# A change to a kernel

A Trainium2 kernel in Tile. Each change is traced through the code before it is run; then its result is given, and at the end why.

## The inputs

From the reference program:

~~~python
D_MODEL = 1024
BATCH = 1
SEQ = 1024
DEPTH = 1
CHUNK = 64
MIX_W = D_MODEL
FOX_W = MIX_W // 2
LRU_W = MIX_W - FOX_W
FOX_HEADS = 8
FOX_HD = FOX_W // FOX_HEADS
LRU_BLOCKS = 8
LRU_BW = LRU_W // LRU_BLOCKS
LRU_C = 8.0
CONV_K = 4
D_FF = 4 * D_MODEL
Q_BLOCK = 128
LN_EPS = 1e-5
DN_ALPHA = (2.0 * DEPTH) ** 0.25
DN_BETA = (8.0 * DEPTH) ** -0.25
Q_OFF = 0
K_OFF = Q_OFF + FOX_W
V_OFF = K_OFF + FOX_W
LX_OFF = V_OFF + FOX_W
LG_OFF = LX_OFF + LRU_W
FG_OFF = LG_OFF + LRU_W
IN_COLS = FG_OFF + FOX_HEADS
kernel_name = "fox_rglru_macaron_deepnorm_block"
_drawn_inputs = setup_inputs
def setup_inputs(seed: int = 0) -> dict:
    key = jax.random.key(seed)
    ks = iter(jax.random.split(key, 32))
    f32 = jnp.float32
    def nrm(shape, scale):
        return jax.random.normal(next(ks), shape, f32) * scale
    d_in, d_ff = D_MODEL ** -0.5, D_FF ** -0.5
    x = jax.random.normal(next(ks), (BATCH, SEQ, D_MODEL), f32)
    w_in = nrm((DEPTH, D_MODEL, IN_COLS), d_in)
    w_in = w_in.at[:, :, V_OFF:V_OFF + FOX_W].multiply(DN_BETA)
    a0 = jax.random.uniform(next(ks), (DEPTH, LRU_W), f32, 0.9, 0.999)
    p = a0 ** (1.0 / LRU_C)
    lru_lambda = jnp.log(p) - jnp.log1p(-p)
    return {
        "x": x,
        "ffn1_w_gate": nrm((DEPTH, D_MODEL, D_FF), d_in),
        "ffn1_w_up": nrm((DEPTH, D_MODEL, D_FF), d_in),
        "ffn1_w_down": nrm((DEPTH, D_FF, D_MODEL), d_ff * DN_BETA),
        "ln1_g": 1.0 + nrm((DEPTH, D_MODEL), 0.02),
        "ln1_b": nrm((DEPTH, D_MODEL), 0.02),
        "w_in": w_in,
        "b_forget": 3.0 + nrm((DEPTH, FOX_HEADS), 0.1),
        "conv_w": nrm((DEPTH, CONV_K, LRU_W), CONV_K ** -0.5),
        "conv_b": nrm((DEPTH, LRU_W), 0.02),
        "rg_wa": nrm((DEPTH, LRU_BLOCKS, LRU_BW, LRU_BW), LRU_BW ** -0.5),
        "rg_ba": nrm((DEPTH, LRU_BLOCKS, LRU_BW), 0.02),
        "rg_wx": nrm((DEPTH, LRU_BLOCKS, LRU_BW, LRU_BW), LRU_BW ** -0.5),
        "rg_bx": nrm((DEPTH, LRU_BLOCKS, LRU_BW), 0.02),
        "lru_lambda": lru_lambda,
        "w_out": nrm((DEPTH, MIX_W, D_MODEL), (MIX_W ** -0.5) * DN_BETA),
        "ln2_g": 1.0 + nrm((DEPTH, D_MODEL), 0.02),
        "ln2_b": nrm((DEPTH, D_MODEL), 0.02),
        "ffn2_w_gate": nrm((DEPTH, D_MODEL, D_FF), d_in),
        "ffn2_w_up": nrm((DEPTH, D_MODEL, D_FF), d_in),
        "ffn2_w_down": nrm((DEPTH, D_FF, D_MODEL), d_ff * DN_BETA),
        "ln3_g": 1.0 + nrm((DEPTH, D_MODEL), 0.02),
        "ln3_b": nrm((DEPTH, D_MODEL), 0.02),
    }
def setup_inputs(seed=0):
    import zlib
    import numpy as np
    out = dict(_drawn_inputs(seed))
    spreads = {}
    factors = {'ln1_g': 2.671,
     'b_forget': 64.0,
     'rg_ba': 30.05,
     'rg_bx': 28.697,
     'ln2_g': 2.831,
     'ln2_b': 2.847,
     'ln3_g': 7.538,
     'ln3_b': 7.769}
    for name, (base, spread) in spreads.items():
        noise = np.random.default_rng([zlib.crc32(name.encode()), seed]).standard_normal(out[name].shape)
        drawn = base * np.exp(spread * noise) if base else spread * noise
        out[name] = __import__('jax').numpy.asarray(drawn.astype(out[name].dtype))
    for name, factor in factors.items():
        out[name] = (out[name] * factor).astype(out[name].dtype)
    return out
~~~

## The kernel

This version passes the check below. Parts that the changes do not touch are left out, as marked.

~~~python
import math
from contextlib import ExitStack, contextmanager
import concourse.bass as bass
import concourse.tile as tile
from concourse import mybir
from concourse._compat import with_exitstack
from concourse.masks import make_identity
F32 = mybir.dt.float32
F32R = mybir.dt.float32r
I32 = mybir.dt.int32
AF = mybir.ActivationFunctionType
ALU = mybir.AluOpType
PSUM = bass.MemoryType.PSUM
DRAM = bass.MemoryType.DRAM
P = 128
D = 1024
T = 1024
FF = 4096
KT = D // P
NT = T // P
H = 512
FOX = 512
HEADS = 8
Q_OFF, K_OFF, V_OFF, LX_OFF, LG_OFF, FG_OFF = 0, 512, 1024, 1536, 2048, 2560
ALPHA = 2.0 ** 0.25
EPS = 1e-5
VW = 256 + 2 * HEADS
PRODUCTS = {
    1: (4, ("11", "22", ALU.add), ((0, 0, 1), (1, 1, 1))),
    2: (5, ("11", None, None), ((1, 0, 1), (1, 1, -1))),
    3: (0, ("12", "22", ALU.subtract), ((0, 1, 1), (1, 1, 1))),
    4: (3, ("21", "11", ALU.subtract), ((0, 0, 1), (1, 0, 1))),
    5: (6, ("22", None, None), ((0, 0, -1), (0, 1, 1))),
    6: (1, ("11", "12", ALU.add), ((1, 1, 1),)),
    7: (2, ("21", "22", ALU.add), ((0, 0, 1),)),
}
GELU_C = math.sqrt(2.0 / math.pi)
LINE = 64
EDGE = 40
def f32(ap):
    return ap.bitcast(F32)
class Block:
    def __init__(self, ctx, tc):
        self.tc, self.nc, self.ctx = tc, tc.nc, ctx
        self.n = 0
        self.A, self.xT = {}, {}
        def pool(name, bufs=1, **kw):
            return ctx.enter_context(tc.tile_pool(name=name, bufs=bufs, **kw))
        self.edge = pool("edge", side="right")
        self.edge.tile([P, EDGE], F32, name="edge")
        self.const = pool("const")
        self.rawp = pool("rawp", 2)
        self.rowp = pool("rowp", NT)
        self.small = pool("small", 4)
        self.dram = pool("scr", 1, space=DRAM)
        nc = self.nc
        self.ident = self.const.tile([P, P], F32, name="ident")
        make_identity(nc, self.ident)
        self.eps = self.const.tile([P, 1], F32, name="eps")
        nc.vector.memset(self.eps, EPS)
    @contextmanager
    def pool(self, name, bufs=1, **kw):
        with self.tc.tile_pool(name=self.nm(name), bufs=bufs, reuse_waits="tile", **kw) as p:
            yield p
    @contextmanager
    def banks(self):
        with self.pool("bank", 6, space=PSUM) as ps, self.pool("sum", 2, space=PSUM) as xs:
            self.sum_bank = lambda: xs.tile([P, H], F32, tag="x", name=self.nm("x"))
            yield lambda: ps.tile([P, H], F32, tag="b", name=self.nm("b"))
    def fetch(self, dst, src):
        if self.fetched is None:
            self.fetched = self.nc.sync.dma_start(dst, src)
        else:
            with self.tc.issue_after(self.fetched.ins):
                self.fetched = self.nc.sync.dma_start(dst, src)
    def row(self):
        return self.rowp.tile([P, D], F32, tag="row", name=self.nm("row"))
    def open_acc(self, src, half):
        if half == 0:
            self.acc = [self.row() for _ in range(NT)]
        for i in range(4 * half, 4 * half + 4):
            self.fetch(self.acc[i], src[i * P:(i + 1) * P, :])
            self.scale_acc(i)
    def scale_acc(self, i):
        self.nc.scalar.activation(self.acc[i], self.acc[i], AF.Copy, scale=ALPHA)
    @contextmanager
    def psum(self):
        with self.pool("psS", 2, space=PSUM) as self.psS, self.pool("psA", 4, space=PSUM) as self.psA:
            yield
    def nm(self, s):
        self.n += 1
        return f"{s}_{self.n}"
    def s_tile(self):
        return self.psS.tile([P, 2, H], F32, tag="s", name=self.nm("s"))
    def s_banks(self):
        s = self.s_tile()
        return iter([s[:, 0, :], s[:, 1, :]]).__next__
    def a_tile(self):
        return self.psA.tile([P, H], F32, tag="a", name=self.nm("a"))
    def raw(self, shape):
        return self.rawp.tile(shape, F32, tag="raw", name=self.nm("raw"))
    def split(self, src, shape, pool, tag):
        nc = self.nc
        hi = pool.tile(shape, F32R, tag=tag, name=self.nm("hi"))
        lo = pool.tile(shape, F32R, tag=tag, name=self.nm("lo"))
        nc.scalar.copy(hi, src)
        nc.vector.tensor_tensor(lo, src, f32(hi), ALU.subtract)
        return hi, lo
    def split_ws(self, src, k):
        hi, lo = (self.wsp.tile([P, 4 * VW], F32R, tag="ws", name=self.nm("w"))[:, 0:D].rearrange("p (k c) -> p k c", k=k) for _ in range(2))
        self.nc.scalar.copy(hi, src)
        self.nc.vector.tensor_tensor(lo, src, f32(hi), ALU.subtract)
        return hi, lo
    def mm3(self, out, lhs, rhs, first, last, goes_on=False):
        mm = self.nc.tensor.matmul
        (ah, al), (bh, bl) = lhs, rhs
        mm(out, ah, bh, start=first, stop=False, skip_group_check=goes_on)
        mm(out, ah, bl, start=False, stop=False, skip_group_check=goes_on)
        return mm(out, al, bh, start=False, stop=last, skip_group_check=goes_on)
    def open_xT(self, pool, half):
        self.xT[half] = [[pool.tile([P, 4, H], F32R, tag=f"w{2 * n + l}", name=self.nm("xT")) for l in range(2)] for n in range(2)]
    def x_parts(self, half, k):
        return tuple(t[:, k % 4, :] for t in self.xT[half][k // 4])
    def to_xT(self, i, in_s):
        nc = self.nc
        cols = slice((i % 4) * P, (i % 4 + 1) * P)
        bank = self.s_banks() if in_s else self.a_tile
        for half in range(2):
            xh, xl = (t[:, :, cols] for t in self.xT[i // 4][half])
            pt = self.transposed(self.acc[i], half, bank)
            nc.scalar.copy(xh, pt)
            self.mark = nc.vector.tensor_tensor(xl, pt, f32(xh), ALU.subtract)
        self.scale_acc(i)
    def load_gb(self, g, b, gb):
        for t, v in zip(gb, (g, b)):
            self.fetch(t, bass.AP(tensor=v.tensor, offset=v.offset, ap=[[0, P], [1, D]]))
        self.nc.gpsimd.tensor_scalar(gb[0], gb[0], -1.0, 1.0, op0=ALU.mult, op1=ALU.mult)
        self.gb = gb
    def layer_norm(self, i):
        nc, v, gb = self.nc, self.nc.vector, self.gb
        a = self.acc[i]
        st = self.small.tile([P, 2, 6], F32, tag="st", name=self.nm("st"))
        for j in range(2):
            v.bn_stats(st[:, j, :], a[:, j * H:(j + 1) * H])
        s = self.small.tile([P, 8], F32, tag="ln", name=self.nm("ln"))
# ... lines 146 to 154 left out
    def project(self, out, w, half, wsl=slice(0, P)):
        for k in range(KT):
            self.mm3(out, (w[0][:, k, wsl], w[1][:, k, wsl]), self.x_parts(half, k), k == 0, k == KT - 1)
    def down_tile(self, i, f_tiles, scale, halves=(0, 1)):
        ts = slice(i * P, (i + 1) * P)
        for d in halves:
            ds = slice(d * H, (d + 1) * H)
            pa = self.a_tile()
            for n, (h, w) in enumerate(f_tiles):
                self.mm3(pa, tuple(v[:, ts] for v in h), tuple(v[:, ds] for v in w), n == 0, n == len(f_tiles) - 1)
            self.nc.vector.scalar_tensor_tensor(self.acc[i][:, ds], pa, scale, self.acc[i][:, ds], op0=ALU.mult, op1=ALU.add)
    def open_blocks(self, pool, names):
        for n in names:
            t = tuple(pool.tile([P, KT if n == "1" else 4, H], F32R, name=self.nm("A" + n)) for _ in range(2))
            if n == "1":
                self.A["11"] = tuple(v[:, 0:4, :] for v in t)
                self.A["12"] = tuple(v[:, 4:KT, :] for v in t)
            else:
                self.A[n] = t
    def transposed(self, rows, half, bank):
        pt = bank()
        for k in range(4):
            c = (4 * half + k) * P
            self.nc.tensor.transpose(pt[:, k * P:(k + 1) * P], rows[:, c:c + P], self.ident)
        return pt.rearrange("p (k t) -> p k t", t=P)
    def block_parts(self, name, j, src):
        hi, lo = (t[:, :, j * P:(j + 1) * P] for t in self.A[name])
        self.nc.scalar.copy(hi, src)
        self.nc.vector.tensor_tensor(lo, src, f32(hi), ALU.subtract)
    def block_1(self, j, half, rows, bank):
        self.block_parts(("11", "12")[half], j, self.transposed(rows, half, bank))
    def blocks_2(self, rows, bank, t21, s):
        nc, v = self.nc, self.nc.vector
        r1, r2 = rows[0:4], rows[4:NT]
        for j in range(4):
            nc.scalar.copy(t21[j], self.transposed(r2[j], 0, bank))
            a22 = self.transposed(r2[j], 1, bank)
            v.tensor_tensor(s[j], a22, t21[j], ALU.add)
            self.block_parts("s1", j, s[j])
            self.block_parts("22", j, a22)
        yield
        a11 = []
        for j in range(4):
            a11.append(self.transposed(r1[j], 0, bank))
            v.tensor_tensor(s[j], s[j], a11[j], ALU.subtract)
            self.block_parts("s2", j, s[j])
            yield
        for j in range(4):
            v.tensor_tensor(t21[j], a11[j], t21[j], ALU.subtract)
            self.block_parts("s3", j, t21[j])
            yield
        for j in range(4):
            a12 = self.transposed(r1[j], 1, bank)
            v.tensor_tensor(s[j], a12, s[j], ALU.subtract)
            self.block_parts("s4", j, s[j])
            yield
    def gu_views(self, *ws):
        return [w.rearrange("(k p) f -> p k f", p=P) for w in ws]
    def first_raws(self, *ws):
        raws = [self.raw([P, KT, 2 * P]) for _ in ws]
        def load(half):
            ks = slice(4 * half, 4 * half + 4)
            for r, w in zip(raws, self.gu_views(*ws)):
                self.nc.sync.dma_start(r[:, ks, :], w[:, ks, 0:2 * P])
        return raws, load
    def gate_up(self, wg, wu, h_d, rows, bank, tp, wsp, raws, later=(), aside=None):
        nc, v = self.nc, self.nc.vector
        A = self.A
        def block(dt=F32):
            return wsp.tile([P, 4, P], dt, tag="ws", name=self.nm("ws"))
        def two_blocks():
            return block(F32R), block(F32R)
        def parts(src, to=None):
            hi, lo = to or two_blocks()
            nc.scalar.copy(hi, src)
            v.tensor_tensor(lo, src, f32(hi), ALU.subtract)
            return hi, lo
        def less(x, y):
            t = tp.tile([P, 4, P], F32, tag="t", name=self.nm("t"))
            v.tensor_tensor(t, x, y, ALU.subtract)
            return t
        def quarters(r):
            return r[:, 0:4, 0:P], r[:, 0:4, P:], r[:, 4:KT, 0:P], r[:, 4:KT, P:]
        def weights(pair, view, w):
# ... lines 239 to 242 left out
            w["21"] = parts(b21)
            t1 = less(b12, b11)
            t2 = less(b22, t1)
            w["t2"] = parts(t2)
            w["t1"] = parts(t1)
            w["t3"] = parts(less(b22, b12))
            w["22"] = parts(b22)
            w["t4"] = parts(less(b21, t2))
        def first_pair(gate, up):
            both = gate, up
            b = [quarters(r) for r in raws]
            homes = {n: [two_blocks() for _ in both] for n in ("11", "21")}
            t21, s = ([block() for _ in range(4)] for _ in range(2))
            blocks = self.blocks_2(rows, bank, t21, s)
            t = {}
            def fill(m, n, src):
                k = both.index(m)
                m.w[n] = parts(src, homes[n][k] if n in homes else None)
            for m, q in zip(both, b):
                fill(m, "11", q[0])
            gate.one()
            up.one()
            for m, q in zip(both, b):
                t["1", m] = less(q[1], q[0])
                fill(m, "t1", t["1", m])
            if later:
                with self.tc.issue_after(up.mark.ins):
                    later[0]()
            for m, q in zip(both, b):
                fill(m, "21", q[2])
            if later:
                gate.two()
                up.two()
            for m, q in zip(both, b):
                t["2", m] = less(q[3], t["1", m])
            next(blocks)
            if later:
                later[1]()
            else:
                gate.two()
                up.two()
            for m in both:
                m.five()
                next(blocks)
                next(blocks)
            for m, q in zip(both, b):
                fill(m, "t4", less(q[2], t["2", m]))
                m.four_alone()
                if m is gate:
                    for _ in range(4):
                        next(blocks)
            for m in both:
                fill(m, "t2", t["2", m])
                m.six_five()
                next(blocks)
                next(blocks)
            for m, q in zip(both, b):
                fill(m, "t3", less(q[3], q[1]))
                m.seven_four()
            for m, q in zip(both, b):
                fill(m, "22", q[3])
                m.three_alone()
        class Matrix:
            def __init__(m, rows, s1, u, s5):
                m.w, m.s1, m.u, m.s5 = {}, s1, u, s5
                m.c = [r[:, k * H:(k + 1) * H] for k in range(2) for r in rows]
            def product(m, n, a, x=None):
                new = x is None
                if new:
                    x = bank()
                for k in range(4):
                    self.mm3(x, tuple(t[:, k, :] for t in m.w[n]), tuple(t[:, k, :] for t in A[a]), new and k == 0, k == 3, not new)
                return x
            def one(m):
                m.sum = self.sum_bank()
                for k in range(4):
                    m.mark = self.mm3(m.sum, tuple(t[:, k, :] for t in m.w["11"]), tuple(t[:, k, :] for t in A["11"]), k == 0, k == 3)
                nc.scalar.copy(m.s1, m.sum)
            def two(m):
                v.tensor_tensor(m.c[0], m.product("21", "12"), m.s1, ALU.add)
            def six(m):
                nc.scalar.copy(m.u, m.product("t2", "s2", m.sum))
            def five(m):
                m.z = m.product("t1", "s1")
                nc.scalar.copy(m.s5, m.z)
            def seven(m):
                v.tensor_tensor(m.c[3], m.product("t3", "s3", m.sum), m.s5, ALU.add)
            def three(m):
                v.tensor_tensor(m.c[1], m.product("22", "s4", m.z), m.u, ALU.add)
            def four(m):
                nc.scalar.copy(m.c[2], m.product("t4", "22", m.sum))
            def four_alone(m):
                nc.scalar.copy(m.c[2], m.product("t4", "22"))
            def six_five(m):
                m.six()
                v.tensor_tensor(m.c[1], m.u, m.s5, ALU.add)
            def seven_four(m):
                m.seven()
                v.tensor_tensor(m.c[2], m.c[2], m.sum, ALU.add)
            def three_alone(m):
                v.tensor_tensor(m.c[1], m.product("22", "s4"), m.c[1], ALU.add)
        def silu(g):
            for t in g:
                nc.scalar.activation(t, t, AF.Silu)
        def halves(r):
            return r[:, 0:H], r[:, H:]
        pending = None
        for pair in range(FF // P // 2):
            if pair == 0:
                g0, h0, first, fifth, uu, g1, h1, u = (self.row() for _ in range(8))
                homes = list(zip(halves(first), halves(uu), halves(fifth)))
                gate, up = Matrix((g0, g1), *homes[0]), Matrix((h0, h1), *homes[1])
            else:
                g0, g1, uu, h0, h1, u = (self.row() for _ in range(6))
                gate, up = (Matrix(r, r[1][:, 0:H], x, r[0][:, H:]) for r, x in zip(((g0, g1), (h0, h1)), halves(uu)))
            def finish(pair=pair, g=(g0, g1), h=(h0, h1), u=u):
                for x, y in zip(h, g):
                    v.tensor_tensor(x, x, y, ALU.mult)
                (a11, a21), (a12, a22) = (halves(x) for x in h)
                s5 = g[0][:, 0:H]
                v.tensor_tensor(u[:, 0:H], a11, a22, ALU.add)
                v.tensor_tensor(u[:, H:], a21, a22, ALU.add)
                v.tensor_tensor(s5, a11, a12, ALU.add)
                v.tensor_tensor(a21, a21, a11, ALU.subtract)
                v.tensor_tensor(a12, a12, a22, ALU.subtract)
                d = h_d[pair // 4][:, pair % 4].rearrange("r p t -> p r t")
                for n, t in enumerate((*h, u)):
                    nc.gpsimd.dma_start(d[:, 2 * n:2 * n + 2], t.rearrange("p (r t) -> p r t", r=2))
                return nc.gpsimd.dma_start(d[:, 6], s5)
            def end(pair=pair, finish=finish):
                store = finish()
                if aside is not None and pair == 2:
                    with self.tc.issue_after(store.ins):
                        aside()
            if pair == 0:
                first_pair(gate, up)
                silu((g0, g1))
                end()
                continue
            for m, view in zip((gate, up), self.gu_views(wg, wu)):
                weights(pair, view, m.w)
            for m in (gate, up):
                m.one()
                if pending:
                    pending()
                for step in ("two", "six", "five", "seven", "three"):
                    getattr(m, step)()
                def pending(m=m, gate=gate, g=(g0, g1), end=end, last=pair == FF // P // 2 - 1):
                    m.four()
                    if m is gate:
                        silu(g)
                    elif not last:
                        end()
        pending()
        return finish
    def down_ffn(self, wd, h_d, ln, order, vp, wp, finish, src, hooks, tail, after=None):
        nc, v = self.nc, self.nc.vector
        NQ, last = FF // P // 8, len(order) - 1
        wd_v = wd.rearrange("(q two p) d -> two p q d", two=2, p=P)
        with self.pool("dn_gb") as gp, self.pool("dn_b") as bp, self.pool("dn_t", 2) as tp:
            places = {"11": bp, "22": vp, "21": wp, "12": wp}
            blocks, raws, banks = {}, {}, {}
            self.fetched = None
            def load(slot):
                if slot >= NQ * len(order):
                    return
                n, q = divmod(slot, NQ)
                idx, (b, c, _), _ = PRODUCTS[order[n]]
                raws[slot] = self.raw([P, 4, H])
                self.fetch(raws[slot], h_d[q][idx].rearrange("f p t -> p f t"))
                for name in (b, c):
                    if name and (name, q) not in blocks:
                        t = blocks[name, q] = places[name].tile([P, 4, H], F32, tag=f"w{q}", name=self.nm("wd"))
                        j = int(name[1]) - 1
                        self.fetch(t, wd_v[int(name[0]) - 1][:, 4 * q:4 * q + 4, j * H:(j + 1) * H])
            def parts(src, home):
                if home:
                    t = home[0].tile([P, 4, H], F32R, tag=home[1], name=self.nm("ws"))
                    hi, lo = t[:, 0:2, :], t[:, 2:4, :]
                else:
                    hi, lo = (self.wsp.tile([P, 4 * VW], F32R, tag="ws", name=self.nm("ws"))[:, 0:2 * H]
                              .rearrange("p (k c) -> p k c", k=2) for _ in range(2))
                nc.scalar.copy(hi, src)
                self.mark = v.tensor_tensor(lo, src, f32(hi), ALU.subtract)
                return [(hi[:, k, :], lo[:, k, :]) for k in range(2)]
            def operands(n, f):
                q, j = divmod(f, 4)
                k = (f - 4 * NQ + tail) // 2 if n == last else -1
                homes = [(p, f"w{k}") if 0 <= k < 4 else None for p in (vp, wp)]
                b, c, op = PRODUCTS[order[n]][1]
                x = parts(raws[NQ * n + q][:, j:j + 2, :], homes[0])
                y = blocks[b, q][:, j:j + 2, :]
                if c:
                    t = tp.tile([P, 2, H], F32, tag="t", name=self.nm("t"))
                    v.tensor_tensor(t, y, blocks[c, q][:, j:j + 2, :], op)
                    y = t
                return list(zip(x, parts(y, homes[1])))
            def product(n, f, t, x, y):
                self.mm3(banks[n][t], tuple(p[:, t * P:(t + 1) * P] for p in x), y, f == 0, f == 4 * NQ - 1)
            def add(n, t, m, j, sign):
                a = self.acc[4 * m + t][:, j * H:(j + 1) * H]
                v.scalar_tensor_tensor(a, banks[n][t], 0.5 * sign, a, op0=ALU.mult, op1=ALU.add)
            def adds(n, t):
                return [lambda c=c: add(n, t, *c) for c in PRODUCTS[order[n]][2]]
            def norm(i):
                self.layer_norm(i)
            def rest():
                with self.tc.issue_after(self.mark.ins):
                    finish()
            def open_gb():
                self.load_gb(*ln, [gp.tile([P, D], F32, name=self.nm("gb")) for _ in range(2)])
            tasks = {(0, 3): [rest], (1, 0): [lambda: self.open_acc(src, 0)], (2, 0): [lambda: self.open_acc(src, 1)], (3, 8): [open_gb]}
            for n in range(last):
                for t in range(4):
                    tasks[n + 1, (9 if n < 2 else 2) + t] = adds(n, t)
            for (n, f), g in hooks(norm).items():
                tasks.setdefault((n, f), []).extend(g)
            for slot in range(2):
                load(slot)
            for n in range(len(order)):
                if n % 2 == 0:
                    banks[n] = [self.a_tile() for _ in range(4)]
                else:
                    s = [self.s_tile() for _ in range(2)]
                    banks[n] = [s[t // 2][:, t % 2, :] for t in range(4)]
                held = []
                for f in range(4 * NQ):
                    if f % 2 == 0:
                        two = operands(n, f)
                    held.append((f, *two[f % 2]))
                    if n < last or f < 4 * NQ - tail:
                        for t in range(4):
                            product(n, f, t, *held[-1][1:])
                        held = []
                    for g in tasks.get((n, f), []):
# ... lines 478 to 490 left out
    def log1p_exp_neg_abs(self, pool, x, shape):
        nc = self.nc
        e, z, z2, s = (pool.tile(shape, F32, name=self.nm("lp")) for _ in range(4))
# ... lines 494 to 505 left out
    def mixer_consts(self, conv_w, conv_b, wa, ba, wx, bx, lam, b_forget, w_in):
        nc, c = self.nc, self.const
        self.cw = c.tile([P, 4, 4], F32, name="cw")
        for k in range(4):
            nc.gpsimd.dma_start(self.cw[:, :, k], conv_w[k].rearrange("(c p) -> p c", p=P))
        vecs = []
        for nme, v in (("cb", conv_b), ("hba", ba.rearrange("b j -> (b j)")), ("hbx", bx.rearrange("b j -> (b j)")), ("lam", lam)):
            t = c.tile([P, 4], F32, name=nme)
            nc.gpsimd.dma_start(t, v.rearrange("(c p) -> p c", p=P))
            vecs.append(t)
        self.cb, self.hba, self.hbx, lam_t = vecs
        for t in (self.hba, self.hbx):
            nc.vector.tensor_scalar(t, t, 0.5, None, op0=ALU.mult)
        self.sp2 = c.tile([P, 4], F32, name="sp2")
        self.spm4 = c.tile([P, 4], F32, name="spm4")
        l1p = self.log1p_exp_neg_abs(c, lam_t, [P, 4])
        nc.vector.tensor_scalar(lam_t, lam_t, -1.0, 0.0, op0=ALU.mult, op1=ALU.max)
        nc.vector.tensor_tensor(l1p, l1p, lam_t, ALU.add)
        nc.vector.tensor_scalar(self.sp2, l1p, 2.0, None, op0=ALU.mult)
        nc.vector.tensor_scalar(self.spm4, l1p, -4.0, None, op0=ALU.mult)
        self.gate_src = [w.rearrange("(c two) i j -> two c i j", two=2) for w in (wa, wx)]
        self.gate_raw = c.tile([P, 2, P], F32, name="gate_raw")
        nc.gpsimd.memset(self.gate_raw, 0.0)
        self.bf = c.tile([P, HEADS], F32, name="bf")
        nc.gpsimd.dma_start(self.bf, bass.AP(tensor=b_forget.tensor, offset=b_forget.offset, ap=[[0, P], [1, HEADS]]))
        wr = c.tile([P, KT, HEADS], F32, name="wfr")
        nc.gpsimd.dma_start(wr, w_in.rearrange("(k p) f -> p k f", p=P)[:, :, FG_OFF:FG_OFF + HEADS])
        self.fgz = c.tile([P, HEADS, NT], F32, name="fgz")
        self.wf = wr
        self.tri = c.tile([P, P], F32, name="tri")
        self.ones = c.tile([P, P], F32, name="ones")
        nc.gpsimd.memset(self.ones, 1.0)
        nc.gpsimd.affine_select(self.tri, self.ones, pattern=[[1, P]], compare_op=ALU.is_ge, fill=0.0, base=0, channel_multiplier=-1)
    def gate_w(self, c, tp):
        raw = self.gate_raw
        for n, src in enumerate(self.gate_src):
            for b in range(2):
                self.nc.gpsimd.dma_start(raw[b * 64:(b + 1) * 64, n, b * 64:(b + 1) * 64], src[b, c])
        return self.split(raw, [P, 2, P], tp, "gw")
    def lru(self, c, half, s, tp, mix, state, between):
        nc, v = self.nc, self.nc.vector
        def tmp(tag, shape=(P, H), dt=F32):
            return tp.tile(list(shape), dt, tag=tag, name=self.nm(tag))
        zx = tp.tile([P, H + LINE], F32, tag="zx", name=self.nm("zx"))[:, 0:H + 3]
# ... lines 550 to 554 left out
        if half == 0:
            state["z"] = self.small.tile([P, 3], F32, tag="zc", name=self.nm("zc"))
# ... lines 557 to 590 left out
        if half == 0:
            state["h"] = self.small.tile([P, 1], F32, tag="hc", name=self.nm("hc"))
# ... lines 593 to 597 left out
    def forget(self):
# ... lines 599 to 615 left out
        self.cum_d = self.dram.tile([HEADS, T], F32, name="cum_d")
        nc.sync.dma_start(self.cum_d.rearrange("h (i t) -> (h i) t", t=P), ct)
    def columns(self, w_in, *offs):
        r = self.raw([P, 2, KT, P])
        for n, off in enumerate(offs):
            self.nc.sync.dma_start(r[:, n], w_in.rearrange("(k p) f -> p k f", p=P)[:, :, off:off + P])
        return [self.split_ws(r[:, n], KT) for n in range(2)]
    def mixer_in(self, w_in, lw, qw, later):
        nc = self.nc
        wv = w_in.rearrange("(k p) f -> p k f", p=P)
        self.q_d, self.k_d = (self.dram.tile([HEADS // 2, 2, P, T], F32, name=f"{n}_d") for n in "qk")
        self.v_d = self.dram.tile([HEADS, T, P], F32, name="v_d")
        self.mix_lru = []
        with self.tc.tile_pool(name="lru_t", bufs=1, reuse_waits="tile") as tp, \
                self.tc.tile_pool(name="lru_g", bufs=4, reuse_waits="tile") as gp, \
                self.tc.tile_pool(name="ev", bufs=3, reuse_waits="tile") as ev:
            def lru_half(c, half):
                s = self.s_tile()
                self.project(s[:, 0, :], lw[0], half)
                self.project(s[:, 1, :], lw[1], half)
                for g in later[:2]:
                    g()
                self.lru(c, half, s, tp, mix, state, lambda: qk_half(c, half))
            def qk_half(c, half):
# ... lines 640 to 646 left out
                for n, (scale, dst) in enumerate(zip((-0.125, 1.0), (self.q_d, self.k_d))):
                    hl = [ev.tile([P, H], F32R, tag="ev", name=self.nm("ev")) for _ in range(2)]
# ... lines 649 to 652 left out
            def v_tile(i):
# ... lines 654 to 666 left out
                hl = ev.tile([P, 4, 2, 64], F32R, tag="ev", name=self.nm("evv"))
# ... lines 668 to 674 left out
            for c in range(4):
                mix = tuple(self.hp.tile([P, T], F32R, tag="h", name=self.nm("mix")) for _ in range(2))
# ... lines 677 to 693 left out
                for g in range(2):
                    ks = slice(4 * g, 4 * g + 4)
                    hi, lo = (self.wsp.tile([P, 4, VW], F32R, tag="ws", name=self.nm("wv")) for _ in range(2))
# ... lines 697 to 707 left out
    def out_w(self, w_out, row0):
        wv = w_out.rearrange("(f p) d -> p f d", p=P)
        for c in range(2):
            r = self.raw([P, 2, D])
            f0 = row0 // P + 2 * c
            self.nc.sync.dma_start(r, wv[:, f0:f0 + 2, :])
            for j in range(2):
                yield tuple(t[:, 0, :] for t in self.split_ws(r[:, j:j + 1, :], 1))
    def attention(self, w_out, mixp, ln, normed):
# ... lines 717 to 719 left out
        with self.pool("att_p", 3) as pp, self.pool("att_t", 1) as tp, self.pool("att_pt", 6) as ptp, self.pool("att_qk", 2, side="right") as qkp:
            def load(h):
                cum = qkp.tile([P, T], F32, tag="cum", name=self.nm("cum"))
                q, kh, kl = (qkp.tile([P, T], F32R, tag=t, name=self.nm(t)) for t in ("q", "kh", "kl"))
                vt = qkp.tile([P, NT, P], F32R, tag="v", name=self.nm("v"))
# ... lines 725 to 734 left out
            def probs(h, i):
# ... lines 736 to 745 left out
                p = pp.tile([P, T], F32, tag="p", name=self.nm("p"))
                nc.gpsimd.affine_select(cum[:, ts], cum[:, ts], pattern=[[-1, P]], compare_op=ALU.is_ge, fill=1e30, base=0, channel_multiplier=1)
                m = self.small.tile([P, 4], F32, tag="m", name=self.nm("m"))
# ... lines 749 to 753 left out
            def to_pT(h, i, p):
                if i % 2:
                    pts[h, i // 2] = [tuple(ptp.tile([P, 4, 256], F32R, tag="pt", name=self.nm("pt")) for _ in range(2))
# ... lines 757 to 789 left out
            mix_d = [self.dram.tile([2, P, T], F32, name=f"mix{c}_d") for c in range(3)]
# ... lines 791 to 794 left out
            MIXES = 46, 48, 52
            fill = [(i, d) for i in range(NT) for d in range(2)]
            AHEAD = 3
            heads[0] = load(0)
            def out_tile():
                i, d = tiles.pop(0)
                self.down_tile(i, list(zip(mix + [mixes[3]], w_fox)), 1.0, (d,))
                if d:
                    self.layer_norm(i)
                    normed(i)
            for n in range(len(units) + AHEAD + 1):
                if n < len(units):
# ... lines 807 to 809 left out
                    if i == NT - 1:
                        if h % 2 == 0:
                            outs[h // 2] = tp.tile([P, T], F32, tag="o", name=self.nm("o"))
                        else:
                            mixes[h // 2] = tuple(mixp.tile([P, T], F32R, tag="h", name=self.nm("mix")) for _ in range(2))
# ... lines 815 to 817 left out
                if 0 <= n - AHEAD - 1 < len(units):
                    h, i = units[n - AHEAD - 1]
                    if i % 2 == 0:
                        values(h, i // 2)
                        if h == HEADS - 1:
                            tiles += [(i + 1, 0), (i + 1, 1), (i, 0), (i, 1)]
                if fill and (n < 2 or n % 8 in (2, 3, 4)):
                    i, d = fill.pop(0)
                    self.down_tile(i, lru_tiles, 1.0, (d,))
                if 45 <= n < 53 and n % 2:
                    w_fox.append(next(w_steps))
                if n in MIXES:
                    mix.append(tuple(self.hp.tile([P, T], F32R, tag="h", name=self.nm("mix")) for _ in range(2)))
                    for l in range(2):
                        nc.sync.dma_start(f32(mix[-1][l]), mix_d[len(mix) - 1][l])
                    if len(mix) == 3:
                        self.load_gb(*ln, [self.hp.tile([P, T], F32, tag="h", name=self.nm("gb")) for _ in range(2)])
# ... lines 835 to 838 left out
def kernel_body(
    ctx: ExitStack,
    tc: tile.TileContext,
    x, ffn1_w_gate, ffn1_w_up, ffn1_w_down, ln1_g, ln1_b, w_in, b_forget, conv_w, conv_b,
    rg_wa, rg_ba, rg_wx, rg_bx, lru_lambda, w_out, ln2_g, ln2_b,
    ffn2_w_gate, ffn2_w_up, ffn2_w_down, ln3_g, ln3_b,
    out,
):
    nc = tc.nc
    blk = Block(ctx, tc)
    xf = x[0]
    h_d = [[blk.dram.tile([7, 4, P, H], F32, name=f"h{n}{q}_d") for q in range(4)] for n in range(2)]
    x2_d = blk.dram.tile([T, D], F32, name="x2_d")
    REST = ("s1", "s2", "s4", "s3")
    with blk.pool("xl", side="right") as xl, blk.pool("x1") as x1, blk.pool("gu_t", 4) as tp, blk.pool("x22") as x22, \
            blk.pool("gu_ws", 16) as wsp, blk.banks() as bank, ExitStack() as inner:
        blk.open_blocks(x1, ("1",))
        blk.open_blocks(x22, ("22",))
        blk.open_blocks(xl, ("s3", "s1", "s2"))
        rows = [blk.row() for _ in range(4)]
        x2 = inner.enter_context(ExitStack())
        xp = x2.enter_context(blk.pool("x2", 4, side="right"))
        rows += [xp.tile([P, D], F32, tag="x2", name=blk.nm("x2")) for _ in range(4)]
        def open_s4():
            x2.close()
            blk.open_blocks(inner.enter_context(blk.pool("s4", side="right")), ("s4",))
        raws, load = blk.first_raws(ffn1_w_gate[0], ffn1_w_up[0])
        warm = bank()
        for _ in range(12):
            nc.tensor.transpose(warm[:, 0:P], blk.ident, blk.ident)
        for half in range(2):
            for i in range(4):
                nc.sync.dma_start(rows[i][:, half * H:(half + 1) * H], xf[i * P:(i + 1) * P, half * H:(half + 1) * H])
            load(half)
        for i in range(4, NT):
            nc.sync.dma_start(rows[i], xf[i * P:(i + 1) * P, :])
        def block_1(half):
            for j in range(4):
                blk.block_1(j, half, rows[j], bank)
        block_1(0)
        finish = blk.gate_up(ffn1_w_gate[0], ffn1_w_up[0], h_d[0], rows, bank, tp, wsp, raws, (lambda: block_1(1), open_s4), lambda: blk.mixer_consts(
            conv_w[0], conv_b[0], rg_wa[0], rg_ba[0], rg_wx[0], rg_bx[0], lru_lambda[0], b_forget[0], w_in[0]))
    with blk.psum():
        left = ExitStack()
        blk.wsp = left.enter_context(blk.pool("mx_ws", 8))
        with blk.pool("dn_v", side="right") as vp, blk.pool("dn_w", side="right") as wp:
            first = []
            def hooks(norm):
                def xT(i, in_s):
                    return lambda: blk.to_xT(i, in_s)
                def lru_columns():
                    first.append(blk.columns(w_in[0], LX_OFF, LG_OFF))
                n = [lambda i=i: norm(i) for i in range(4)]
                return {
                    (5, 0): [lambda: blk.open_xT(vp, 0)], (5, 7): [n[0]], (5, 11): [n[1], xT(0, False)], (5, 15): [xT(1, False)],
                    (6, 3): [n[2]], (6, 7): [n[3], xT(2, True)], (6, 11): [xT(3, True)], (6, 13): [lru_columns],
                }
            blk.down_ffn(ffn1_w_down[0], h_d[0], (ln1_g[0], ln1_b[0]), (5, 1, 4, 7, 3, 6, 2), vp, wp, finish, xf, hooks, 0)
            blk.open_xT(wp, 1)
            first.append(blk.columns(w_in[0], Q_OFF, K_OFF))
            blk.hp = left.enter_context(blk.pool("mx", 8))
            blk.mixer_in(w_in[0], *first, [lambda i=i: blk.to_xT(i, False) for i in range(4, NT)])
        mp = left.enter_context(blk.pool("mxp", 2))
        blk.fetched = None
        tiles, out_tile = blk.attention(w_out[0], mp, (ln2_g[0], ln2_b[0]),
                      lambda i: nc.gpsimd.dma_start(x2_d[(i + 4) % NT * P:((i + 4) % NT + 1) * P, :], blk.acc[i]))
        rows = blk.acc[4:] + blk.acc[:4]
        right = ExitStack()
        xr = right.enter_context(blk.pool("xr", side="right"))
        wsp = right.enter_context(blk.pool("gu_ws", 16, side="right"))
        blk.open_blocks(xr, ("22", "1"))
        for j in range(4):
            bank = blk.s_banks()
            for half in range(2):
                blk.block_1(j, half, rows[j], bank)
            if tiles:
                out_tile()
        while tiles:
            out_tile()
        left.close()
    with blk.pool("xl") as xl, blk.pool("gu_t", 4) as tp, blk.banks() as bank:
        blk.open_blocks(xl, REST)
        raws, load = blk.first_raws(ffn2_w_gate[0], ffn2_w_up[0])
        load(0)
        load(1)
        finish = blk.gate_up(ffn2_w_gate[0], ffn2_w_up[0], h_d[1], rows, bank, tp, wsp, raws)
    right.close()
    with blk.psum(), blk.pool("dn_ws", 10) as blk.wsp, blk.pool("dn_v", side="right") as vp, blk.pool("dn_w", side="right") as wp:
        def store(i):
            t = (i + 4) % NT
            nc.sync.dma_start(out[0, t * P:(t + 1) * P, :], blk.acc[i])
        def hooks(norm):
            n = [lambda i=i: (norm(i), store(i)) for i in range(4)]
            return {(5, 7): [n[0]], (5, 13): [n[1]], (7, 0): [n[2]], (7, 1): [n[3]]}
        blk.down_ffn(ffn2_w_down[0], h_d[1], (ln3_g[0], ln3_b[0]), (5, 1, 4, 7, 3, 6, 2), vp, wp, finish, x2_d, hooks, 10, store)
_INS = ['x', 'ffn1_w_gate', 'ffn1_w_up', 'ffn1_w_down', 'ln1_g', 'ln1_b', 'w_in', 'b_forget', 'conv_w', 'conv_b',
        'rg_wa', 'rg_ba', 'rg_wx', 'rg_bx', 'lru_lambda', 'w_out', 'ln2_g', 'ln2_b',
        'ffn2_w_gate', 'ffn2_w_up', 'ffn2_w_down', 'ln3_g', 'ln3_b']
_OUTS = [((1, T, D), 'float32')]
def kernel(**inputs):
    import numpy as _np
    import concourse.bacc as _bacc
    import concourse.tile as _tile
    from concourse import mybir as _mybir
    from concourse.bass_utils import run_bass_kernel_spmd as _run
    nc = _bacc.Bacc("TRN2", target_bir_lowering=False, num_devices=1)
    arrays, args = {}, []
    for name in _INS:
        a = _np.ascontiguousarray(inputs[name])
        arrays[f"in_{name}_dram"] = a
        args.append(nc.dram_tensor(f"in_{name}_dram", a.shape, _mybir.dt.from_np(a.dtype), kind="ExternalInput").ap())
    for i, (shape, dtype) in enumerate(_OUTS):
        dt = _mybir.dt.from_np(_np.dtype(dtype))
        args.append(nc.dram_tensor(f"out_{i}_dram", shape, dt, kind="ExternalOutput").ap())
    with _tile.TileContext(nc) as tc:
        kernel_body(tc, *args)
    r = _run(nc, [arrays], core_ids=[0])
    return r.results[0]["out_0_dram"]
~~~

## The check

Each version is built for the chip and then run in the instruction-level simulator with its race detector on. The run must end, and the outputs must be finite and agree with the reference within bounds. A version can fail by a data race, a semaphore race, a deadlock, NaN or inf, wrong values, a read of memory that it has not written, or a refusal by the build. The simulator fills memory that was never written with NaN and refuses most reads of bytes that still belong to an earlier tile. Tile gives a tile its slot at its first write; tiles of one tag take their slots in the order in which the code first writes them, while other ready work may be reordered; a deadlock over slots is found when the kernel is built.

## Change 1, to the kernel above

~~~diff
--- before.py
+++ after.py
@@ -1,5 +1,5 @@
 import math
-from contextlib import ExitStack, contextmanager
+from contextlib import ExitStack, contextmanager, nullcontext
 import concourse.bass as bass
 import concourse.tile as tile
 from concourse import mybir
@@ -36,6 +36,7 @@
 }
 GELU_C = math.sqrt(2.0 / math.pi)
 LINE = 64
+ENGINES = {mybir.EngineType.PE, mybir.EngineType.DVE, mybir.EngineType.Activation}
 EDGE = 40
 def f32(ap):
     return ap.bitcast(F32)
@@ -186,13 +187,15 @@
     def blocks_2(self, rows, bank, t21, s):
         nc, v = self.nc, self.nc.vector
         r1, r2 = rows[0:4], rows[4:NT]
+        a22 = []
         for j in range(4):
             nc.scalar.copy(t21[j], self.transposed(r2[j], 0, bank))
-            a22 = self.transposed(r2[j], 1, bank)
-            v.tensor_tensor(s[j], a22, t21[j], ALU.add)
+            a22.append(self.transposed(r2[j], 1, bank))
+            v.tensor_tensor(s[j], a22[j], t21[j], ALU.add)
             self.block_parts("s1", j, s[j])
-            self.block_parts("22", j, a22)
-        yield
+            for k in ((0,), (1,), (), (2, 3))[j]:
+                self.block_parts("22", k, a22[k])
+            yield
         a11 = []
         for j in range(4):
             a11.append(self.transposed(r1[j], 0, bank))
@@ -258,58 +261,68 @@
             def fill(m, n, src):
                 k = both.index(m)
                 m.w[n] = parts(src, homes[n][k] if n in homes else None)
+            def steps(n):
+                for _ in range(n):
+                    next(blocks)
+            if later:
+                later[0](0)
             for m, q in zip(both, b):
                 fill(m, "11", q[0])
             gate.one()
+            for m, q in zip(both, b):
+                t["1", m] = less(q[1], q[0])
+            if later:
+                later[0](1)
             up.one()
             for m, q in zip(both, b):
-                t["1", m] = less(q[1], q[0])
                 fill(m, "t1", t["1", m])
-            if later:
-                with self.tc.issue_after(up.mark.ins):
-                    later[0]()
+                fill(m, "21", q[2])
             for m, q in zip(both, b):
-                fill(m, "21", q[2])
+                t["2", m] = less(q[3], t["1", m])
             if later:
                 gate.two()
+                steps(1)
                 up.two()
-            for m, q in zip(both, b):
-                t["2", m] = less(q[3], t["1", m])
-            next(blocks)
-            if later:
+                steps(3)
                 later[1]()
             else:
+                steps(4)
                 gate.two()
                 up.two()
-            for m in both:
-                m.five()
-                next(blocks)
-                next(blocks)
-            for m, q in zip(both, b):
-                fill(m, "t4", less(q[2], t["2", m]))
-                m.four_alone()
-                if m is gate:
-                    for _ in range(4):
-                        next(blocks)
-            for m in both:
-                fill(m, "t2", t["2", m])
-                m.six_five()
-                next(blocks)
-                next(blocks)
-            for m, q in zip(both, b):
-                fill(m, "t3", less(q[3], q[1]))
-                m.seven_four()
+            x = bank()
+            steps(2)
+            gate.five(x)
+            fill(gate, "t4", less(b[0][2], t["2", gate]))
+            x = bank()
+            steps(2)
+            up.five(x)
+            fill(up, "t4", less(b[1][2], t["2", up]))
+            gate.four_alone()
+            steps(2)
+            fill(gate, "t2", t["2", gate])
+            up.four_alone()
+            steps(2)
+            gate.six_five()
+            fill(up, "t2", t["2", up])
+            homes["22"] = [two_blocks() for _ in both]
+            fill(gate, "t3", less(b[0][3], b[0][1]))
+            up.six_five()
+            steps(2)
+            fill(up, "t3", less(b[1][3], b[1][1]))
+            gate.seven_four()
+            steps(2)
+            up.seven_four()
             for m, q in zip(both, b):
                 fill(m, "22", q[3])
+            for m in both:
                 m.three_alone()
         class Matrix:
             def __init__(m, rows, s1, u, s5):
                 m.w, m.s1, m.u, m.s5 = {}, s1, u, s5
                 m.c = [r[:, k * H:(k + 1) * H] for k in range(2) for r in rows]
-            def product(m, n, a, x=None):
-                new = x is None
-                if new:
-                    x = bank()
+            def product(m, n, a, x=None, new=False):
+                if x is None:
+                    x, new = bank(), True
                 for k in range(4):
                     self.mm3(x, tuple(t[:, k, :] for t in m.w[n]), tuple(t[:, k, :] for t in A[a]), new and k == 0, k == 3, not new)
                 return x
@@ -322,8 +335,8 @@
                 v.tensor_tensor(m.c[0], m.product("21", "12"), m.s1, ALU.add)
             def six(m):
                 nc.scalar.copy(m.u, m.product("t2", "s2", m.sum))
-            def five(m):
-                m.z = m.product("t1", "s1")
+            def five(m, x=None):
+                m.z = m.product("t1", "s1", x, x is not None)
                 nc.scalar.copy(m.s5, m.z)
             def seven(m):
                 v.tensor_tensor(m.c[3], m.product("t3", "s3", m.sum), m.s5, ALU.add)
@@ -375,7 +388,8 @@
                     with self.tc.issue_after(store.ins):
                         aside()
             if pair == 0:
-                first_pair(gate, up)
+                with self.tc.manual_schedule(engines=ENGINES) if later else nullcontext():
+                    first_pair(gate, up)
                 silu((g0, g1))
                 end()
                 continue
@@ -875,8 +889,7 @@
         def block_1(half):
             for j in range(4):
                 blk.block_1(j, half, rows[j], bank)
-        block_1(0)
-        finish = blk.gate_up(ffn1_w_gate[0], ffn1_w_up[0], h_d[0], rows, bank, tp, wsp, raws, (lambda: block_1(1), open_s4), lambda: blk.mixer_consts(
+        finish = blk.gate_up(ffn1_w_gate[0], ffn1_w_up[0], h_d[0], rows, bank, tp, wsp, raws, (block_1, open_s4), lambda: blk.mixer_consts(
             conv_w[0], conv_b[0], rg_wa[0], rg_ba[0], rg_wx[0], rg_bx[0], lru_lambda[0], b_forget[0], w_in[0]))
     with blk.psum():
         left = ExitStack()
~~~

### Trace

1. The diff, hunk by hunk.
- Import of `nullcontext`; a set `ENGINES` of PE, DVE and Activation.
- `blocks_2`: keeps the four `a22` banks in a list, yields after each of four trips, and writes A["22"] pieces in the pattern (0),(1),(),(2,3). Touches tag "b" (6 banks), tag "ws" (16) and the x2 rows.
- `first_pair`: new order of fills, products and `next(blocks)`. It takes both `block_1` halves inside, creates banks `x` early, and adds a home for "22". Touches tags "ws", "b", "x", "t", "row".
- `product` and `five`: an optional given bank with `new`.
- `first_pair` of the first FFN runs under `manual_schedule(engines=ENGINES)`.
- The outer `block_1(0)` call moves inside; `later` becomes `(block_1, open_s4)`.

2. Does the generator have enough yields? It yields 4 (r2 trips), 4 (s2), 4 (s3), 4 (s4), so 16. With `later`: 1+3+2+2+2+2+2+2 = 16. Without: 4 plus the same 12 = 16. No `StopIteration`, and no trip is left unrun.

3. Are operands complete before their products?
- `one` reads "11", filled by `later[0](0)`. `two` reads "12", filled by `later[0](1)`, which precedes it.
- `five` reads s1, complete after step 4. `four_alone` reads "22": trip 3 writes pieces 2 and 3, so it is also complete after step 4.
- `six` reads s2 (complete at 8) and is issued at 12. `seven` reads s3 (complete at 12).
- `three_alone` reads s4, complete at 16.
- In the second FFN, `self.A["11"]` and "12" are written before `gate_up`.
Every read has its writer.

4. Is `open_s4` called too early? It closes the x2 pool after step 4. The last x2 reads are `self.transposed(r2[3], ...)` in that step; later transposes take `r1`. s4 needs 2 x 8 KiB = 16 KiB, the size of the four 4 KiB x2 rows. Closed.

5. Start flags of `five(x)`: `new` is `x is not None`, true, so k == 0 gets `start=True` and `skip_group_check` is False. `three_alone` and `four_alone` pass no `x`, so they take a fresh bank with `new` set True. `six` and `seven` pass `m.sum` with `new` False and accumulate on the bits that `one` set. Since a start clears its whole bank, it matters that `x` shares its bank with no sum; they are separate one-bank tiles. Values are right.

6. Banks of tag "b", 6 slots, in program order. Step 3 holds `a22[2]`, step 4 adds `a22[3]` and a short-lived t21 bank: 3. Then `a11[0]`, `a11[1]`, gate's `x`, freed by the copy to s5; then `a11[2]`, `a11[3]`, up's `x`: 5. `four_alone` comes after that with 4 + 1. The s3 steps then free the a11 banks. Never above 6.

7. Tag "ws", 16 slots. First writes: "11" 4, t1 4, "21" 4 = 12; `t21[0]`, `s[0]` = 14. "11" is freed by both `one`, "21" by both `two`. After step 4: t1 4 + t21 4 + s 4 = 12. t4 replaces t1, gate's t2 makes at most 14, and up's t4 goes at `up.four_alone`. At `gate.six_five` there are s 4 + t2 2, with t21 finished at step 12. The "22" homes take slots at their first write, near the end. It fits.

8. Tag "row": `self.rowp = pool("rowp", NT)`, 8 slots. `rows[0:4]` take four; `rows[4:]` live in x2. Pair 0 makes eight more: `g0, h0, first, fifth, uu, g1, h1, u`. Is there room in program order?
- `gate.one` writes `first`: 5.
- `gate.two` writes `g0`, `up.two` writes `h0`: 7. `first` is then read out: 6.
- `gate.five` writes `fifth`: 7.
- `four_alone` writes upper halves of `g0` and `h0`: no new slot.
- `gate.six_five`: `nc.scalar.copy(m.u, ...)` writes `uu`: 8, full.
- The same call then writes `m.c[1]`, which is `g1[:, 0:H]`: a ninth row.

9. Which row can be released by then? `fifth` is read by this instruction and again by both `seven`. `uu` is read by it and by up's half. `g0` and `h0` are results. `rows[0]` is last read by `a12 = self.transposed(r1[j], 1, bank)` with j = 0, step 13. Twelve steps have run, so all four r1 rows are live. The only source of a slot is the step 13 transpose on PE, which stands later in the code.

10. Could that transpose go ahead? Before the change it could: at its `gate.six_five` the count was also 8 with g1 the ninth, and other ready work, up's t2 split and the transposes, could be reordered ahead of the stalled DVE add. Now all three engines are under `manual_schedule`, whose name says that the written order is kept; its body is not printed.
- DVE order: gate's add into g1, then up's t2 `lo` subtract from `fill(up, "t2", t["2", up])`, later gate's t3 `lo`.
- PE order: gate's six, up's six (`up.six_five()`), then the step 13 transposes.
- Up's six includes `mm(out, al, bh, ...)` with `al` the t2 `lo`.
So: g1 add waits for the slot of `rows[0]`; the slot waits for the step 13 transpose; the transpose follows up's six on PE; up's six waits for t2 `lo`; that subtract follows the g1 add on DVE. The chain closes. The Trainium skill's PSUM page says VectorE queues are strict FIFO, and its TensorE page that matmuls stay in program order (only weight loads move ahead), so the hardware opens no way round either.

11. Does the second FFN have this cycle? There `later` is empty and `nullcontext()` leaves reordering free. All 8 row slots are held by `acc` at entry, and `gate.one`'s copy to `first` already needs an r2 row freed by later transposes; reordering supplies it. No cycle from the row tag there.

12. Weighing: yields, operand order, banks, "ws" slots and start flags all hold. The row tag needs nine slots of eight at `gate.six_five` in the ordered section, and the release lies behind work that depends on the blocked DVE instruction. This is a slot cycle independent of timing, so the build should find it. The remaining doubt is whether `manual_schedule` truly fixes the order rather than only preferring it. The forecast is a deadlock.

Verdict before the run: it deadlocks (chance of passing: 14 in 100).

### Result

The version deadlocked.

~~~text
DeadlockException: Deadlock detected!
Tile raw_125_670 (needed by I-671, InstDMACopy from kernel.py::243) is waiting for a slot of tag 'raw' of pool 'rawp' (bufs=2); all of that tag's slots are held by raw_27_131, raw_28_132.
Tile row_35_167 (needed by I-523, InstTensorTensor from kernel.py::351) is waiting for a slot of tag 'row' of pool 'rowp' (bufs=8); all of that tag's slots are held by row_18_120, row_19_121, row_20_122, row_21_123, row_30_162, row_31_163, row_33_165, row_34_166.
If the tiles on a line above must be live at the same time, raise bufs= for their tag or give some of them another tag.
  line 966, in kernel: with _tile.TileContext(nc) as tc:
~~~

## Trying a fix

Steps 8 to 10 found this fault: row_35_167 is g1, wanted by I-523. The holders row_18_120 to row_21_123 are rows[0:4]; row_30_162, row_31_163, row_33_165 and row_34_166 are g0, h0, fifth and uu. Two s4 trips have to stand before gate.six_five.

~~~diff
--- before.py
+++ after.py
@@ -302,5 +302,5 @@
             fill(gate, "t2", t["2", gate])
             up.four_alone()
-            steps(2)
+            steps(4)
             gate.six_five()
             fill(up, "t2", t["2", up])
@@ -308,5 +308,4 @@
             fill(gate, "t3", less(b[0][3], b[0][1]))
             up.six_five()
-            steps(2)
             fill(up, "t3", less(b[1][3], b[1][1]))
             gate.seven_four()
~~~

Steps 13 and 14 now make the last reads of rows[0] and rows[1] before g1 and h1 are written, so the count runs 6, 7, 8 of 8. The trips still total 16, open_s4 precedes them, and each holds one bank briefly. The "ws" count stays near 12 of 16, and s[0] and s[1] end earlier. The remaining risk is a fault elsewhere in the ordered section or in left-out lines that the deadlock hid. Chance of passing: 84 in 100.

The patched version passed the check.

The run confirms that the patch cures the fault for the check; it was not run on a chip. "Two s4 trips have to stand before gate.six_five" overstates the need. For the wait for `g1`, one trip ahead of `up.six_five()` would do. If the order is fixed per engine, as step 10 takes it, the second trip could stay after `up.six_five()`: its transpose follows up's six on PE, and that six waits for nothing queued behind the add into `h1`. This was not run, and the body of `manual_schedule` is not printed. That second trip is more order than this chain needs. In written order the "ws" count over the moved steps runs from 6 down to 4, not near 12, so it fits all the same. The written order of gate's six ahead of both trips is given up, in both FFNs; `manual_schedule` stays.

## Why change 1 failed

Under a fixed order, the read that frees a slot must not have to wait for the write that needs the slot, nor for work queued behind that write. The rule comes from the code (`bufs` = `NT` = 8) and from the deadlock that the build reported.

In the original kernel the two `next(blocks)` after `gate.six_five()` stood before up's t2 fill and `up.six_five()`. The transposes that free `rows[0]` and `rows[1]` therefore did not wait for up's six, and nothing fixed the engines' order.

On a chip. The build stops while the instructions are being ordered, so no program exists and nothing reaches a chip.

The trace in hindsight. Steps 8 to 10 decided it, and they hold. Step 10 credits the original's safety to reordering alone and does not say that its written order already put the releasing transposes before up's six. It inferred from the name `manual_schedule`, whose body is not printed, that the written order is binding; the deadlock supports that reading. Step 11's claim that the second FFN has no such cycle is consistent with the patched version, which keeps `nullcontext()` there. The trace did not foresee the reported wait on tag 'raw', likely a consequence.

To carry over. When a stretch of code is put under a fixed engine order, count each tag's live tiles at every first write in written order. Where the count passes `bufs`, check that the releasing read does not wait, through data or through an engine's order, for the blocked write or for anything queued behind it.
